# A change to a kernel

A Trainium2 kernel in raw Bass. Each change is traced through the code before it is run; then its result is given, and at the end why.

## The inputs

From the reference program:

~~~python
D_MODEL = 1024
BATCH = 1
SEQ = 512
DEPTH = 2
GRID_W = 64
CTX_LEN = 256
HEAD_DIM = 64
NA_HEADS = 4
NA_ROWS = 8
NA_COLS = 16
MLA_HEADS = 4
MLA_Q_LORA = 256
MLA_KV_LORA = 192
MLA_NOPE = 64
MLA_ROPE = 32
MLA_V = 64
SG_GROUPS = 4
SG_CHUNK = 128
SG_WIDTH = 256
GQA_HEADS = 4
GQA_KV_HEADS = 2
N_BRANCH = 4
BRANCH_WIDTH = 256
FFN_DIM = 2816
CONV_WIDTH = 3
Q_BLOCK = 128
ROPE_THETA = 10000.0
EPS = 1e-6
NEG_INF = -1e30
NA_IN = 3 * NA_HEADS * HEAD_DIM
MLA_IN = MLA_Q_LORA + MLA_KV_LORA + MLA_ROPE
SG_IN = 2 * SG_WIDTH
GQA_IN = (GQA_HEADS + 2 * GQA_KV_HEADS) * HEAD_DIM
IN_WIDTH = NA_IN + MLA_IN + SG_IN + GQA_IN
kernel_name = "hybrid_natten_mla_gmlp_gqa_diffusion_block"
~~~

The reference program's inputs, by name, type and shape:

~~~text
x: float32 [1, 512, 1024]
c: float32 [1, 1024]
ctx: float32 [1, 256, 1024]
c_ctx: float32 [1024]
w_ada: float32 [2, 1024, 6144]
b_ada: float32 [2, 6144]
w_in: float32 [2, 1024, 2272]
na_q_norm: float32 [2, 64]
na_k_norm: float32 [2, 64]
na_rpb: float32 [2, 4, 15, 31]
mla_cq_norm: float32 [2, 256]
mla_ckv_norm: float32 [2, 192]
mla_w_uq: float32 [2, 256, 384]
mla_w_ukv: float32 [2, 192, 512]
mla_q_norm: float32 [2, 96]
mla_k_norm: float32 [2, 96]
sg_v_norm: float32 [2, 256]
sg_w_s: float32 [2, 4, 128, 128]
sg_b_s: float32 [2, 4, 128]
gqa_q_norm: float32 [2, 64]
gqa_k_norm: float32 [2, 64]
w_branch: float32 [2, 4, 256, 1024]
w_gate: float32 [2, 4, 1024, 1024]
b_gate: float32 [2, 4, 1024]
w_out: float32 [2, 1024, 1024]
w_up: float32 [2, 1024, 5632]
conv_w: float32 [2, 3, 5632]
conv_b: float32 [2, 5632]
w_down: float32 [2, 2816, 1024]
~~~

## The kernel

This version passes the check below. Parts that the changes do not touch are left out, as marked.

~~~python
from contextlib import ExitStack
import concourse.bass as bass
from concourse import mybir
F32 = mybir.dt.float32
F32R = mybir.dt.float32r
ALU = mybir.AluOpType
ACT = mybir.ActivationFunctionType
AX = mybir.AxisListType
P = 128
D = 1024
KT = D // P
SEQ, CTX = 512, 256
T = SEQ + CTX
# ... lines 14 to 16 left out
NHEAD = 4
# ... lines 18 to 23 left out
NAW = 896
# ... lines 25 to 50 left out
scores s_cross s_tab s_top s_max s_exp s_rinv s_tr s_pt s_pu s_pv s_out s_mul s_hi s_lo
# ... lines 52 to 64 left out
def mod_tiles(l):
    return (ADA_T, 2) if l < DEPTH - 1 else (ADA_T - ADA_1, 1)
def segs(w):
    return [(0, SEQ), (SEQ, CTX)] if w == T else [(0, SEQ)]
def halves(w):
    return [(SEQ, CTX), (0, SEQ)] if w == T else [(0, SEQ // 2), (SEQ // 2, SEQ // 2)]
def stream(s0):
    return 1 if s0 >= SEQ else 0
class Unit:
    def __init__(self, kind, pair, heads, q0, keys, table):
        self.kind, self.pair, self.heads, self.q0, self.keys, self.table = kind, pair, heads, q0, keys, table
        self.n = sum(n for _, n in keys)
        self.groups = [(a, min(a + 4, 2 * self.n // P)) for a in range(0, 2 * self.n // P, 4)]
        self.stores = 2 if kind == "gs" else 1
    def column(self, c):
        for k0, n in self.keys:
            if c < n:
                return k0 + c, n - c
            c -= n
def units(l):
    out = []
    for kind in ("mla", "gs", "na"):
        for p, heads in enumerate(((0, 3), (1, 2)) if kind == "gs" else ((0, 1), (2, 3))):
            for j in range(SEQ // P):
                if kind == "na":
                    k0, n, tc = NA_WIN[j]
                    out.append(Unit(kind, p, heads, j * P, [(SEQ, CTX), (k0, n)], tc))
                else:
                    out.append(Unit(kind, p, heads, j * P, [(0, T)], None))
            if width(l) == T:
                for j in range(CTX // P):
                    out.append(Unit(kind, p, heads, SEQ + j * P, [(SEQ, CTX)], None))
    return out
def units_until(kind, l):
    return max(u for u, x in enumerate(units(l)) if x.kind == kind) + 1
def stores_before(us, u):
# ... lines 101 to 106 stand in the diff
    return sum(on_dve(x, g) == dve for x in us[:u] for g in range(len(x.groups)))
def bank_turns(us):
    turns = []
    for u, x in enumerate(us):
        turns += [("tr", u, g) for g in range(len(x.groups))]
        if u:
            turns.append(("out", u - 1, 0))
    return turns + [("out", len(us) - 1, 0)]
class Tile:
    def __init__(self, name, visit, w, last=True, rows=P):
        self.name, self.visit, self.w, self.last, self.rows = name, visit, w, last, rows
def in_tiles(l):
    w = width(l)
    return [Tile("ckv0", 0, T), Tile("ckv1", 1, T, rows=96), Tile("gk", 2, T), Tile("cq0", 3, w), Tile("cq1", 4, w),
            Tile("gq0", 5, w), Tile("gq1", 6, w), Tile("uk0", 7, T, last=False), Tile("uk1", 7, T), Tile("nk0", 8, T),
            Tile("nk1", 9, T), Tile("uq0", 12, w, last=False), Tile("uq1", 12, w), Tile("nq0", 13, w),
            Tile("nq1", 14, w), Tile("uq2", 15, w, last=False), Tile("uq3", 15, w)]
def turn(t):
    return t if t <= 10 else t + 2
NV_TURNS = (11, 12)
class Item:
    def __init__(self, to, src, rows, w, gain, idx=0, rope=None, z=None):
        self.to, self.src, self.rows, self.w, self.gain, self.idx, self.rope = to, src, rows, w, gain, idx, rope
        self.z = len(src) if z is None else z
def items(l):
    w = width(l)
    at = {x.name: t for t, x in enumerate(in_tiles(l))}
    def mk(h):
        return Item("mk", [(at["uk%d" % h], 0, P, M_64)], (0, P), T, C_MK2, 2 * h, z=2)
    def mq(h):
        return Item("mq", [(at["uq%d" % h], 0, P, M_MLA)], (0, P), w, C_MQ, h, rope=2)
    def gq(t):
        return Item("gq", [(at["gq%d" % t], 0, P, M_64)], (0, P), w, C_GQ, t, rope=0)
    def nq(t):
        return Item("nq", [(at["nq%d" % t], 0, P, M_64)], (0, P), w, C_NAQ, t, z=len(segs(w)))
    def nk(t):
        return Item("nk", [(at["nk%d" % t], 0, P, M_64)], (0, P), T, C_NAK, t, z=2)
    return [Item("ckv", [(at["ckv0"], 0, P, M_192), (at["ckv1"], 0, HD, M_192)], (0, P), T, C_CKV),
            Item("kr", [(at["ckv1"], 64, 96, M_MLA)], (64, 96), T, C_MK, rope=2),
            Item("gk", [(at["gk"], 0, P, M_64)], (0, P), T, C_GK, 0, rope=0),
            Item("cq", [(at["cq0"], 0, P, M_256), (at["cq1"], 0, P, M_256)], (0, P), w, C_CQ),
            gq(0), gq(1), mk(0), mk(1), nk(0), nk(1), mq(0), mq(1), nq(0), nq(1), mq(2), mq(3)]
def events():
    g, s = (lambda t: ("gemm", t)), (lambda i: ("stat", i))
    return [g(0), g(1), s(0), g(2), s(1), g(3), s(2), g(4), s(3), g(5), s(4), g(6), g(7), g(8), s(5), s(6), g(9),
            s(7), g(10), s(8), s(9), ("values", 0), g(11), g(12), s(10), s(11), g(13), s(12), g(14), g(15), g(16),
            s(13), s(14), ("gates", 0), s(15)]
def z_after(its, i):
    return sum(x.z for x in its[:i + 1])
def last_item(its, t):
    return max(i for i, x in enumerate(its) if any(src[0] == t for src in x.src))
def in_counts(l):
    its = items(l)
    n_rope = sum(i.rope is not None for i in its)
    return dict(sq=sum(len(i.src) for i in its), ss=len(its), y0=len(its), y_sq=len(its), newton=2 * len(its),
                in_raw=len(in_tiles(l)), in_zn=sum(i.z for i in its), in_hi=4, in_lo=4, rope_shuf=n_rope,
                rope_step=3 * n_rope, kr_copy=3, sub_gemm=3, nv_copy=4, nv_tr=2, nv_store=2, tok_copy=3, sg_u=2, sg_act=1,
                sg_sq=width(l) // P, sg_y0=1, sg_step=4, sg_vn=width(l) // P, sg_mix=2, sg_add=2, sg_o=2, sg_hi=2,
                sg_lo=2)
# ... lines 166 to 172 stand in the diff
    return dict(sq=KT + 2, sq_sum=KT - 1, out_half=2, ss=2, y0=2, y_sq=2, newton=4, norm_u=2 * KT, norm_hi=2 * KT,
                norm_lo=2 * KT)
def first_norm_counts():
    return dict(sq=KT, y0=1, y_sq=1, newton=2, norm_u=2 * KT, norm_hi=2 * KT, norm_lo=2 * KT)
FIRST_LOADS = (("scale", 0), ("scale", 1), ("x", 0), ("scale", 2), ("x", 1), ("scale", 3), ("x", 2), ("scale", 4),
               ("x", 3), ("scale", 5), ("scale", 6), ("scale", 7), ("shift", 0), ("w", 0), ("shift", 1), ("w", 1),
               ("shift", 2), ("shift", 3), ("shift", 4), ("shift", 5), ("shift", 6), ("shift", 7))
SHIFT_BATCHES = ((0, 2), (2, 4), (4, 8))
def shift_batch(j):
    return next(b for b, (j0, j1) in enumerate(SHIFT_BATCHES) if j < j1)
E7_BEHIND = {T: 4, SEQ: 2}
SPLIT_BEHIND = {T: 1, SEQ: 0}
MERGE_COUNTS = dict(sub_gemm=3 * KT, br_copy=NBR * KT, gate_sig=NBR * KT, gate_mul=NBR * KT,
                    gate_add=(NBR - 1) * KT, y_hi=KT, y_lo=KT)
def up_counts(w, n):
    return dict(up_lin=2 * n, up_tap=(2 * len(segs(w)) - 1) * 2 * n, up_conv=2 * n, up_act=n, up_mul=n, up_hi=n,
                up_lo=n)
def hybrid_backbone_kernel(nc, x_in, cc_in, cb_in, w_ada, w_mod, w_all, par, sg_gain, sg_ws, sg_bs, bias_na, mask_na,
                           adab_in, mats_in, rope_in, out):
    x_spill = nc.dram_tensor("x_spill", (P, KT * T), F32, kind="Internal").ap()
    es = ExitStack()
    with es:
        def sb(name, shape, dt=F32):
            return es.enter_context(nc.sbuf_tensor(name, shape, dt))
        def sem(name):
            return es.enter_context(nc.semaphore(name))
        XY = sb("XY", [P, KT * T])
        H_hi, H_lo = sb("H_hi", [P, KT, T], F32R), sb("H_lo", [P, KT, T], F32R)
        f_at = -(-nc.sbuf_base // 32) * 32
        F_hi, F_lo = sb("F_hi", [P, KT, T], F32R), sb("F_lo", [P, KT, T], F32R)
        FA = nc.alloc_sbuf_tensor_at("FA", [P, 2 * KT, T], F32, offset=f_at)
        W_st = sb("W_st", [P, 2, BW])
        W_hi, W_lo = sb("W_hi", [P, 2, BW], F32R), sb("W_lo", [P, 2, BW], F32R)
        RA = sb("RA", [P, 7680])
        TM = sb("TM", [P, 5, T])
        PAR, MOD = sb("PAR", [P, N_PAR]), sb("MOD", [P, 2, ADA_T + ADA_1])
# ... lines 209 to 212 left out
        SM = sb("SM", [P, 64])
        PS = es.enter_context(nc.psum_tensor("PS", [P, 4096], F32))
        X3 = XY[:, :].rearrange("p (k t) -> p k t", k=KT)
        TAB = XY[:, 0:NHEAD * NAW].rearrange("p (h n) -> p h n", h=NHEAD)
# ... lines 217 to 264 left out
        EPSB = SM[:, 63:64]
        def f_store(f, ft, r0, r1, q0, kind):
            if kind == "na" and q0 < SEQ:
                return f[r0:r1, ft, 0:SEQ].rearrange("p (r c) -> p c r", c=GRID_W)[:, q0 // 8:q0 // 8 + 16, :]
            return f[r0:r1, ft, q0:q0 + P]
        def score_set(u, n):
            at = set_at(u)
            return PS[:, at:at + 2 * T].rearrange("p (h t) -> p h t", h=2)[:, :, 0:n]
        def set_at(u):
            return 1536 * ((u + 1) % 2)
        def f_pairs(f, unit, o):
            kind = unit.kind
            if kind == "gs":
                spots = [(HD * (h % 2), HD * (h % 2) + HD, 6 + h // 2) for h in unit.heads]
            else:
                spots = [(0, P, (2 if kind == "mla" else 0) + unit.pair)]
            return [(f_store(f, ft, r0, r1, unit.q0, kind), o_part(o, r0, r1, unit.q0, kind)) for r0, r1, ft in spots]
        def o_part(o, r0, r1, q0, kind):
            o = o[r0:r1, :]
            return o.rearrange("p (c r) -> p c r", r=8) if kind == "na" and q0 < SEQ else o
        def operands(kind, h):
            if kind == "mla":
                return MQ[h][0:MLA_K, :], MK[h][0:MLA_K, :], MV, HD * h
            r = HD * (h % 2)
            if kind == "na":
# ... lines 290 to 303 left out
        S = {n: sem(n) for n in SIGNALS}
# ... lines 305 to 330 left out
        def _(sp):
# ... lines 332 to 349 left out
            for l in range(DEPTH):
                b0 = B_LAYER * l
                for v, stored in enumerate(IN_BLOCKS):
                    if b0 + v >= 2:
                        load(b0 + v, (b0 + v) % 2, B_LAYER_STORED * l + stored)
                for v, stored in enumerate(MERGE_HEAD):
# ... lines 356 to 368 left out
        def _(pool):
            done_rope = [0]
            def rotate(l):
                tt = nc.gpsimd.tensor_tensor
                for it in items(l):
                    if it.rope is None:
                        continue
# ... lines 376 to 383 left out
                    tt(dl, dl, s, ALU.add).then_inc(S["rope_step"], 1)
# ... lines 385 to 401 left out
            for l in range(DEPTH):
# ... lines 403 to 419 left out
                pool.dma_start(TAB, bias_na[l]).then_inc(S["bias_loaded"], 16)
# ... lines 421 to 423 left out
                for h in range(NHEAD):
                    if l == DEPTH - 1:
                        pool.wait_ge(S["scores"], units_done + units_until("gs", l) - 2 + h)
                    nc.gpsimd.tensor_tensor(TAB[:, h, :], TAB[:, h, :], MASK, ALU.add).then_inc(S["mask_step"], 1)
# ... lines 428 to 441 left out
        def _(pe):
# ... lines 443 to 450 left out
            def gemm(pi, w, slot, terms):
                n = len(terms)
                for s0, sn in segs(w)[::-1] if pi % 2 else segs(w):
                    for k, (c, r, m, hi, lo) in enumerate(terms):
                        for q, (x, y) in enumerate(((W_hi, hi), (W_hi, lo), (W_lo, hi))):
# ... lines 456 to 458 left out
            def gemm_k(pi, w, slot, k, n, hi, lo):
                for s0, sn in segs(w):
                    for q, (x, y) in enumerate(((W_hi, hi), (W_hi, lo), (W_lo, hi))):
# ... lines 462 to 464 left out
            def two_early_tiles(w, b, p):
                n_hi, n_lo = base["norm_hi"] - 2 * KT, base["norm_lo"] - 2 * KT
                for h, (s0, sn) in enumerate(halves(w)):
                    lag = KT if h == 0 else 3
                    for step in range(KT + lag):
                        for t, k in ((0, step), (1, step - lag)):
                            if not 0 <= k < KT:
                                continue
# ... lines 473 to 477 left out
                            for q, (x, y) in enumerate(((W_hi, H_hi), (W_hi, H_lo), (W_lo, H_hi))):
# ... lines 479 to 486 left out
            def f_terms(cols, first, rows=(P, P), m=P):
                return [(c, rows[k % 2], m, F_hi[:, first + k, :], F_lo[:, first + k, :]) for k, c in enumerate(cols)]
# ... lines 489 to 512 left out
            def first_norm():
# ... lines 514 to 528 left out
                for step in range(KT + 2):
                    for t, k in ((1, step - 2), (0, step)):
                        if not 0 <= k < KT:
                            continue
# ... lines 533 to 546 left out
            def statistic(its, i):
                it = its[i]
                c = sum(len(x.src) for x in its[:i])
# ... lines 550 to 552 left out
                for s0, sn in segs(it.w):
                    for q, (_, r0, r1, mat) in enumerate(it.src):
# ... lines 555 to 557 left out
            def in_stage(l, ph):
# ... lines 559 to 567 left out
                def part(pi, w, slot, terms, k0, k1):
                    for k in range(k0, k1):
                        c, r, m, hi, lo = terms[k]
                        for s0, sn in segs(w):
                            for q, (x, y) in enumerate(((W_hi, hi), (W_hi, lo), (W_lo, hi))):
# ... lines 573 to 584 left out
                def value_tiles(due):
                    for p in NV_TURNS:
                        free_pair(p)
                    for g in range(2):
                        b = b0 + V_NV + g
                        have_block(b)
                        for m in range(2):
                            for kk in range(4):
                                k = 4 * g + kk
                                c = 256 * kk + P * m
                                for s0, sn in segs(T):
                                    for q, (x, y) in enumerate(((W_hi, H_hi), (W_hi, H_lo), (W_lo, H_hi))):
# ... lines 597 to 601 left out
                def with_statistics(p, x, terms, due):
                    k = 0
                    for n, i in enumerate(due):
# ... lines 605 to 611 left out
                for what, t in events()[2:]:
                    if what == "stat":
                        due.append(t)
                        continue
# ... lines 616 to 633 left out
                def nv_transposes(at, tbs):
                    for n, (tb, m) in enumerate((tb, m) for tb in tbs for m in range(2)):
# ... lines 636 to 668 left out
                for tb in range(6):
                    o = PS[:, 1536 + 256 * tb:1536 + 256 * tb + 256]
                    for k, r in enumerate((P, HD)):
# ... lines 672 to 690 left out
            def attention(l):
                us, turns = units(l), bank_turns(units(l))
                def chunk(u, i, c, n):
                    q, k, *_ = operands(us[u].kind, us[u].heads[i])
# ... lines 695 to 697 left out
                def scores(u):
                    wait(pe, "s_exp", base["s_exp"] + 2 * (u - 1) if u >= 2 else 0)
                    n = us[u].n
                    if us[u].kind == "mla":
# ... lines 702 to 714 left out
                    ins.then_inc(S["scores"], 1)
                def my_bank(*turn):
                    t = turns.index(turn)
                    if t >= 2:
# ... lines 719 to 721 left out
                        else:
                            dve = on_dve(us[u], g)
                            n = copies_before(us, u, dve) + sum(on_dve(us[u], x) == dve for x in range(g + 1))
                            pe.wait_ge(S["s_pu" if dve else "s_pt"], base["s_pu" if dve else "s_pt"] + n)
                    return bank(6 + t % 2)
                def transposes(u, g):
                    first, stop = us[u].groups[g]
                    nk = us[u].n // P
                    pe.wait_ge(S["s_exp"], base["s_exp"] + 2 * u + (2 if stop > nk else 1))
# ... lines 731 to 735 left out
                    ins.then_inc(S["s_tr"], 1)
                def values(u):
                    b = my_bank("out", u, 0)
                    wait(pe, "s_pt", base["s_pt"] + copies_before(us, u + 1, False))
                    wait(pe, "s_pu", base["s_pu"] + copies_before(us, u + 1, True))
                    pe.wait_ge(S["s_rinv"], base["s_rinv"] + u + 1)
                    nk = us[u].n // P
                    for t in range(nk):
                        kt = us[u].column(P * t)[0] // P
                        for i, h in enumerate(us[u].heads):
                            _, _, v, c = operands(us[u].kind, h)
# ... lines 747 to 749 left out
                    for i, h in enumerate(us[u].heads):
                        o0, e = HD * (h % 2), 44 + 2 * (u % 2) + i
                        ins = mm(b[o0:o0 + HD, P:2 * P], SM[:, e:e + 1].to_broadcast([P, HD]), MT[:, M_ID, :],
# ... lines 753 to 755 left out
                pe.wait_ge(S["rope_step"], base["rope_step"] + 3 * sum(x.rope is not None for x in items(l)))
                pe.wait_ge(S["kr_copy"], base["kr_copy"] + 3)
                pe.wait_ge(S["tok_copy"], base["tok_copy"] + 3)
                scores(0)
                pe.wait_ge(S["sg_add"], base["sg_add"] + 1)
                scores(1)
                pe.wait_ge(S["sg_add"], base["sg_add"] + 2)
                for u in range(len(us)):
                    for g in range(len(us[u].groups)):
                        if g == min(2, len(us[u].groups) - 1) and u + 2 < len(us):
                            scores(u + 2)
# ... lines 767 to 772 left out
            def merge(l, ph):
# ... lines 774 to 784 left out
                def body(i, _):
                    for u in range(2):
                        b = b0 + (NBR + 1) * u
                        if first(i) and u == 0:
# ... lines 789 to 794 left out
                            continue
# ... lines 796 to 801 left out
            def out_tiles(w, k_tiles, free, made, pair_read, tail=False):
# ... lines 803 to 815 left out
                def body(i, _):
                    for u in range(2):
                        if first(i):
                            continue
# ... lines 820 to 828 left out
                for h, (s0, sn) in enumerate(halves(w)):
                    for t in (KT - 2, KT - 1):
# ... lines 831 to 833 left out
                        for k in range(k_tiles):
                            for q, (x, y) in enumerate(((W_hi, F_hi), (W_hi, F_lo), (W_lo, F_hi))):
# ... lines 836 to 843 left out
            def ffn(l):
                w = width(l)
                for g, n in enumerate(GROUPS):
# ... lines 847 to 849 left out
                    def body(i, _):
                        for u in range(4):
                            if first(i) and g == 0 and u < 2:
                                continue
# ... lines 854 to 881 left out
        def _(act):
# ... lines 883 to 912 left out
            def load_root_table():
                op(SM[:, 57:58], EPSB, ACT.Abs_reciprocal_sqrt)
            def first_norm():
# ... lines 916 to 929 left out
                for k in range(KT):
                    for h, (s0, sn) in enumerate(halves(T)):
# ... lines 932 to 939 left out
            def in_stage(l, ph):
# ... lines 941 to 944 left out
                def square(t):
                    nonlocal squares
                    for i, (tile, r0, r1, _) in ((i, src) for i, it in enumerate(its) for src in it.src):
                        if tile != t:
                            continue
                        if squares >= 2:
                            users = [m for m, it in enumerate(its) for _ in it.src]
# ... lines 952 to 956 left out
                def compressed_hi(i):
                    nonlocal n_hi
                    for q, (tile, s0, s1, _) in enumerate(its[i].src):
# ... lines 960 to 963 left out
                later = behind_root = None
                for what, t in events():
                    if what == "values":
# ... lines 967 to 974 left out
                        continue
                    if what == "gates":
# ... lines 977 to 980 left out
                        continue
                    if what == "gemm":
# ... lines 983 to 1007 left out
                        if later is not None:
                            compressed_hi(later)
                            later = None
# ... lines 1011 to 1014 left out
                        continue
# ... lines 1016 to 1026 left out
                    if it.to == "cq" and l:
                        later = t
                    elif it.to in ("cq", "ckv"):
                        compressed_hi(t)
                    if behind_root is not None:
                        square(behind_root)
                        used(0, 0, b0 + tiles[behind_root].visit)
                        behind_root = None
                def store_nv(n, tbs):
                    act.wait_ge(S["nv_tr"], base["nv_tr"] + n + 1)
                    op(NV[:, tbs[0]:tbs[1], :].rearrange("p a b -> p (a b)"),
                       PS[:, 3072:3072 + 256 * (tbs[1] - tbs[0])], ACT.Copy).then_inc(S["nv_store"], 1)
                used(0, 0, b0 + V_TOK)
                store_nv(0, (0, 4))
                used(0, 0, b0 + V_TOK + 1)
                used(0, 0, b0 + V_TOK + 2)
                store_nv(1, (4, 6))
                act.wait_ge(S["block_done"], b0 + V_TOK + 4)
                op(GV[:, :, :], BANKS[:, :, 0:P], ACT.Copy).then_inc(S["tok_copy"], 1)
                act.wait_ge(S["in_zn"], base["in_zn"] + z_after(its, 99))
                op(SV[:, 0:w // P, :], BANKS[:, 0:w // P, P:P + 256], ACT.Gelu_apprx_tanh).then_inc(S["tok_copy"], 1)
                op(SU[:, 0, 0:w], SU[:, 0, 0:w], ACT.Gelu_apprx_tanh).then_inc(S["sg_act"], 1)
                used(0, 0, b0 + V_TOK + 3)
                n_ch = w // P
                act.wait_ge(S["tok_copy"], base["tok_copy"] + 2)
                for n in range(n_ch):
                    op(TM[:, n // 3, 256 * (n % 3):256 * (n % 3) + 256], SV[:, n, :], ACT.Square,
                       accum_out=SM[:, n:n + 1]).then_inc(S["sg_sq"], 1)
                act.wait_ge(S["sg_sq"], base["sg_sq"] + n_ch)
                op(SM[:, 8:8 + n_ch], SM[:, 0:n_ch], ACT.Abs_reciprocal_sqrt, scale=1.0 / 256, bias=EPSB
                   ).then_inc(S["sg_y0"], 1)
                act.wait_ge(S["block_done"], b0 + V_SU1 + 1)
                op(SU[:, 1, 0:w], pair(3, w), ACT.Gelu_apprx_tanh).then_inc(S["sg_u"], 1)
                act.wait_ge(S["block_done"], b0 + V_MV + 1)
                op(MV[:, :, :].rearrange("p a b -> p (a b)"), PS[:, 1536:3072], ACT.Copy).then_inc(S["tok_copy"], 1)
                done[0] = b0 + B_IN
            def attention(l):
# ... lines 1064 to 1070 stand in the diff
                       accum_out=SM[:, 40 + e:41 + e]).then_inc(S["s_exp"], 1)
                def store_hi(u):
                    act.wait_ge(S["s_mul"], base["s_mul"] + u + 1)
                    for o, x in f_pairs(F_hi, us[u], OUT[:, 0:P]):
                        op(o, x, ACT.Copy).then_inc(S["s_hi"], 1)
                def copy_pt(u, g):
                    first, stop = us[u].groups[g]
                    act.wait_ge(S["s_tr"], base["s_tr"] + groups_before(us, u) + g + 1)
                    wait(act, "s_pv", base["s_pv"] + u - 1 if u >= 2 else 0)
                    op(PT[u % 2][:, P * first:P * stop], bank(6 + turns.index(("tr", u, g)) % 2)[:, 0:P * (stop - first)],
                       ACT.Copy).then_inc(S["s_pt"], 1)
# ... lines 1082 to 1087 stand in the diff
                        store_hi(u - 2)
                    if u + 1 < len(us):
                        exp(u + 1, 0)
                    if u >= 2 and later:
                        store_hi(u - 2)
                    if len(us[u].groups) > 1 and not on_dve(us[u], 1):
                        copy_pt(u, 1)
                    if u + 1 < len(us):
                        exp(u + 1, 1)
                    for g in range(2, len(us[u].groups)):
                        copy_pt(u, g)
                    if u == 0:
                        for g in range(2):
                            act.wait_ge(S["sg_o"], base["sg_o"] + g + 1)
                            op(F_hi[:, 4 + g, 0:w], SU[:, g, 0:w], ACT.Copy).then_inc(S["sg_hi"], 1)
                        used(0, 0, done[0] - 2)
                        used(0, 0, done[0] - 1)
                store_hi(len(us) - 2)
                store_hi(len(us) - 1)
                base.advance(**in_counts(l))
                base.advance(**att_counts(l))
            def merge(l, ph):
                begin(act, ph, "pe", "dve")
                w, b0 = width(l), done[0]
                def silu_c(c):
                    act.wait_ge(cb_loaded[c], 16 * (1 + l * (c == 0)))
                    op(CB[c], CB[c], ACT.Silu).then_inc(S["cb_silu"], 1)
                silu_c(0)
                def split_y(k):
                    act.wait_ge(S["gate_add"], base["gate_add"] + 3 * (k + 1))
                    op(F_hi[:, k, 0:w], X3[:, k, 0:w], ACT.Copy).then_inc(S["y_hi"], 1)
                def copies(i, u, b):
                    for r in range(NBR):
                        if r < NBR - 1:
                            act.wait_ge(S["sub_gemm"], i * 6 + (base["sub_gemm"] + 3 * u + r + 1))
                        else:
# ... lines 1124 to 1136 left out
                def body(i, last):
                    for u in range(2):
                        b = b0 + (NBR + 1) * u
                        if first(i) and u == 0:
# ... lines 1141 to 1147 left out
                            continue
# ... lines 1149 to 1161 left out
            def out_tiles(w, name, last_phase=False, tail=None, reloads=0):
                b0 = done[0]
                def body(i, final):
                    for u in range(2):
                        early = tail is not None
                        if early:
                            used(i, 2, b0 + u)
                        if tail is not None:
# ... lines 1170 to 1174 left out
                if tail is None:
# ... lines 1176 to 1205 left out
            def ffn(l, ph):
                w = width(l)
                for g, n in enumerate(GROUPS):
                    begin(act, ph + 2 * g, "pe", "dve")
                    b0, t0 = done[0], sum(GROUPS[:g])
# ... lines 1211 to 1257 left out
        def _(dve):
# ... lines 1259 to 1273 left out
            def newton(r0, r1, w, n, ss, y, t):
# ... lines 1275 to 1278 left out
                stt(t, m, EPS, t, ALU.add, ALU.mult).then_inc(S["newton"], 1)
                dve.wait_ge(S["newton"], b + 1)
                stt(t, t, -3.0, y, ALU.add, ALU.mult).then_inc(S["newton"], 1)
                dve.wait_ge(S["newton"], b + 2)
            n_mod = [0]
            def one_plus_scale(c):
                m = MOD[:, :, c:c + KT]
                nc.vector.tensor_scalar(m, m, 1.0, -0.5, ALU.add, ALU.mult).then_inc(S["mod_step"], 1)
# ... lines 1287 to 1296 left out
            def scale_sums(j):
                dve.wait_ge(scale_loaded[j], 16)
                for c in range(2):
# ... lines 1300 to 1302 left out
                    nc.vector.tensor_tensor_reduce(SCALE_P, SCALE_W[j], CB[c], 1.0, 0.0, ALU.mult, ALU.add,
                                                   MOD[:, c, SC1 + j:SC1 + j + 1]).then_inc(S["scale_acc"], 1)
            def scales(j0, j1):
                dve.wait_ge(S["adab_loaded"], 16)
                dve.wait_ge(S["scale_acc"], 2 * j1)
                for c in range(2):
                    m = MOD[:, c, SC1 + j0:SC1 + j1]
                    tt(m, m, ADAB[:, SC1 + j0:SC1 + j1], ALU.add).then_inc(S["mod_step"], 1)
# ... lines 1311 to 1313 left out
                nc.vector.tensor_scalar(m, m, 1.0, -0.5, ALU.add, ALU.mult).then_inc(S["mod_step"], 1)
                n_mod[0] += 1
                dve.wait_ge(S["mod_step"], n_mod[0])
            def shifts(b):
# ... lines 1318 to 1320 left out
                for c in range(2):
                    m = MOD[:, c, SH1 + j0:SH1 + j1]
                    tt(m, v[:, c, :], ADAB[:, SH1 + j0:SH1 + j1], ALU.add).then_inc(S["sh_add"], 1)
                dve.wait_ge(S["sh_add"], 2 * b + 2)
            def root(w, h):
# ... lines 1326 to 1330 left out
                stt(t, m, EPS, t, ALU.add, ALU.mult).then_inc(S["newton"], 1)
                dve.wait_ge(S["newton"], b + 1)
                stt(t, t, -3.0, y, ALU.add, ALU.mult).then_inc(S["newton"], 1)
# ... lines 1334 to 1340 left out
            def low(w, h, k, sh):
                s0, sn = halves(w)[h]
                dve.wait_ge(S["norm_hi"], base["norm_hi"] + KT * h + k + 1)
                stt(H_lo[:, k, s0:s0 + sn], NU[k % 3][:, s0:s0 + sn], MOD[:, stream(s0), sh + k:sh + k + 1],
                    H_hi[:, k, s0:s0 + sn].bitcast(F32), ALU.add, ALU.subtract).then_inc(S["norm_lo"], 1)
            def first_norm():
# ... lines 1347 to 1349 left out
                nc.vector.tensor_reduce(SH_SUM, MT[:, M_ID, :].rearrange("p (g m) -> p m g", g=4)[:, 0:2, :], AX.X,
                                        ALU.add).then_inc(S["sh_sum"], 1)
# ... lines 1352 to 1356 left out
                stt(NRT, m, EPS, NRT, ALU.add, ALU.mult).then_inc(S["newton"], 1)
                dve.wait_ge(S["newton"], 1)
                stt(NRT, NRT, -3.0, NY0, ALU.add, ALU.mult).then_inc(S["newton"], 1)
# ... lines 1360 to 1368 left out
                def low(k):
                    for h, (s0, sn) in enumerate(halves(T)):
                        dve.wait_ge(S["norm_hi"], 2 * k + h + 1)
                        stt(H_lo[:, k, s0:s0 + sn], NU[k % 3][:, s0:s0 + sn],
                            MOD[:, stream(s0), SH1 + k:SH1 + k + 1], H_hi[:, k, s0:s0 + sn].bitcast(F32),
                            ALU.add, ALU.subtract).then_inc(S["norm_lo"], 1)
# ... lines 1375 to 1392 left out
            def in_stage(l, ph):
# ... lines 1394 to 1403 left out
                order, later = events(), None
                if l:
                    nq1 = order.index(("gemm", next(t for t, x in enumerate(tiles) if x.name == "nq1")))
# ... lines 1407 to 1409 left out
                for what, t in order:
                    if what == "values":
                        used(0, 0, b0 + V_NV)
                        used(0, 0, b0 + V_NV + 1)
                        continue
                    if what == "gates":
                        used(0, 0, b0 + V_SU0)
                        continue
                    if what == "gemm":
                        if tiles[t].last:
                            used(0, 0, b0 + tiles[t].visit)
                        if later is not None:
                            compressed_lo(later)
                            later = None
                        continue
# ... lines 1425 to 1427 left out
                    for q, (tile, s0, s1, _) in enumerate(it.src):
# ... lines 1429 to 1451 left out
                    if it.to == "cq" and l:
                        later = t
                    elif it.to in ("cq", "ckv"):
                        compressed_lo(t)
                    if it.rope is not None:
                        dve.wait_ge(S["in_zn"], base["in_zn"] + z)
                        dl, s = rope_operands(it)
                        wait(dve, "rope_step", base["rope_step"] + 3 * n_rope)
                        nc.vector.stream_shuffle(s, dl, ROT_MLA if it.rope else ROT_GQA).then_inc(S["rope_shuf"], 1)
                        n_rope += 1
                for v in range(V_TOK, V_TOK + 4):
                    used(0, 0, b0 + v)
                n_ch = w // P
                c = [base["sg_step"]]
                ms, y, t = SM[:, 0:n_ch], SM[:, 8:8 + n_ch], SM[:, 16:16 + n_ch]
                def step(ins):
                    ins.then_inc(S["sg_step"], 1)
                    c[0] += 1
                    dve.wait_ge(S["sg_step"], c[0])
                dve.wait_ge(S["sg_loaded"], 48 * (l + 1))
                dve.wait_ge(S["sg_y0"], base["sg_y0"] + 1)
                step(nc.vector.tensor_scalar(ms, ms, 1.0 / 256, EPS, ALU.mult, ALU.add))
                step(tt(t, ms, y, ALU.mult))
                step(stt(t, t, -0.5, y, ALU.mult, ALU.mult))
                step(stt(t, t, 1.5, y, ALU.add, ALU.mult))
                for n in range(n_ch):
                    stt(SV[:, n, :], SV[:, n, :], SM[:, 16 + n:17 + n], SGG, ALU.mult, ALU.mult
                        ).then_inc(S["sg_vn"], 1)
                for g in range(2):
                    dve.wait_ge(S["sg_mix"], base["sg_mix"] + g + 1)
                    o, u = SGO[:, 0:w], SU[:, g, 0:w]
                    if g == 0:
                        dve.wait_ge(S["sg_act"], base["sg_act"] + 1)
                    else:
                        dve.wait_ge(S["sg_u"], base["sg_u"] + 2)
                    wait(dve, "sg_o", base["sg_o"] + g)
                    tt(o.rearrange("p (n q) -> p n q", q=P), pair(3 * g, w).rearrange("p (n q) -> p n q", q=P),
                       SGB[:, g:g + 1, :].to_broadcast([P, n_ch, P]), ALU.add).then_inc(S["sg_add"], 1)
                    dve.wait_ge(S["sg_add"], base["sg_add"] + g + 1)
                    tt(u, o, u, ALU.mult).then_inc(S["sg_o"], 1)
# ... lines 1492 to 1513 stand in the diff
                    first, stop = us[u].groups[g]
                    dve.wait_ge(S["s_tr"], base["s_tr"] + groups_before(us, u) + g + 1)
                    wait(dve, "s_pv", base["s_pv"] + u - 1 if u >= 2 else 0)
                    nc.vector.tensor_copy(PT[u % 2][:, P * first:P * stop],
                                          bank(6 + turns.index(("tr", u, g)) % 2)[:, 0:P * (stop - first)]
                                          ).then_inc(S["s_pu"], 1)
                def inverse(u):
                    e = 2 * (u % 2)
                    dve.wait_ge(S["s_exp"], base["s_exp"] + 2 * u + 2)
                    wait(dve, "s_pv", base["s_pv"] + u - 1 if u >= 2 else 0)
                    nc.vector.reciprocal(SM[:, 44 + e:46 + e], SM[:, 40 + e:42 + e]).then_inc(S["s_rinv"], 1)
                def scaled(u):
                    b = bank(6 + turns.index(("out", u, 0)) % 2)
                    dve.wait_ge(S["s_pv"], base["s_pv"] + u + 1)
                    wait(dve, "s_lo", base["s_lo"] + stores_before(us, u))
                    nc.vector.tensor_copy(OUT, b[:, 0:2 * P]).then_inc(S["s_out"], 1)
                    dve.wait_ge(S["s_out"], base["s_out"] + u + 1)
                    tt(OUT[:, 0:P], OUT[:, 0:P], OUT_R, ALU.mult).then_inc(S["s_mul"], 1)
                def store_lo(u):
                    dve.wait_ge(S["s_hi"], base["s_hi"] + stores_before(us, u + 1))
                    for (lo, x), (hi, _) in zip(f_pairs(F_lo, us[u], OUT[:, 0:P]),
                                                f_pairs(F_hi, us[u], OUT[:, 0:P])):
                        sub(lo, x, hi).then_inc(S["s_lo"], 1)
                maximum(0)
                maximum(1)
                for u in range(len(us)):
# ... lines 1540 to 1554 stand in the diff
                            sub(F_lo[:, 4 + g, 0:w], SU[:, g, 0:w], F_hi[:, 4 + g, 0:w]).then_inc(S["sg_lo"], 1)
                        used(0, 0, done[0] - 2)
                        used(0, 0, done[0] - 1)
                store_lo(len(us) - 2)
                scaled(len(us) - 1)
                store_lo(len(us) - 1)
                base.advance(**in_counts(l))
                base.advance(**att_counts(l))
            def merge(l, ph):
                begin(dve, ph, "pe", "act")
                w, b0 = width(l), done[0]
                n_mod_tiles, streams = mod_tiles(l)
                per = 2 * n_mod_tiles // KT
                def mod_tile(i, s):
                    dve.wait_ge(mod_loaded[s % 2], i * (8 * per) + (8 * ADA_T * l + 16 * (s // 2 + 1)))
                    for c in range(streams):
                        if first(i) and s == 0:
                            dve.wait_ge(S["cb_silu"], 2 * l + c + 3)
                        wait(dve, "mod_acc", i * (per * streams) + (2 * ADA_T * l + streams * s + c))
                        if s == 0:
                            wait(dve, "mod_fold", i * streams + KT * l)
                        k = per * c + s
                        nc.vector.tensor_tensor_reduce(MOD_P, MOD_W[s % 2], CB[c], 1.0, 0.0, ALU.mult, ALU.add,
                                                       MOD_ACC[:, k:k + 1]).then_inc(S["mod_acc"], 1)
                def fold(i):
                    dve.wait_ge(S["mod_acc"], i * (per * streams) + (2 * ADA_T * l + streams * per))
                    for c in range(streams):
                        tt(MOD[:, c, bass.ds(i * per + ADA_1, per)], MOD_ACC[:, per * c:per * (c + 1)],
                           ADAB[:, bass.ds(i * per + (ADA_T * l + ADA_1), per)], ALU.add).then_inc(S["mod_fold"], 1)
                def split_y(k):
                    dve.wait_ge(S["y_hi"], base["y_hi"] + k + 1)
                    sub(F_lo[:, k, 0:w], X3[:, k, 0:w], F_hi[:, k, 0:w]).then_inc(S["y_lo"], 1)
                def body(i, last):
                    for u in range(2):
                        b = b0 + (NBR + 1) * u
                        y = XY[:, bass.ds(i * (2 * T) + u * T, w)]
# ... lines 1591 to 1595 left out
                        for r in range(NBR):
# ... lines 1597 to 1603 left out
                            if r:
# ... lines 1605 to 1607 left out
                                tt(y, y, t, ALU.add).then_inc(S["gate_add"], 1)
# ... lines 1609 to 1624 left out
            def out_tiles(w, gate, name, last_phase=False, tail=None, reloads=0):
                b0 = done[0]
                def body(i, final):
                    for u in range(2):
                        early = tail is not None
# ... lines 1630 to 1636 left out
                        for c, (s0, sn) in enumerate(segs(w)):
                            x = XY[:, bass.ds(i * (2 * T) + (u * T + s0), sn)]
                            ins = stt(x, pair(u)[:, s0:s0 + sn], MOD[:, c, bass.ds(i * 2 + (gate + u), 1)], x,
                                      ALU.mult, ALU.add)
                        ins.then_inc(S[name], 1)
                        if tail is not None and u == 0 and not first(i):
                            dve.wait_ge(S["sq"], i * 2 + (base["sq"] + 1))
                            dve.wait_ge(S["sq_sum"], i * 2 + (base["sq_sum"] - 1))
                            tt(TT[:, 0:w], TT[:, 0:w], SQ[0][:, 0:w], ALU.add).then_inc(S["sq_sum"], 1)
                        if tail is not None and u == 1:
                            dve.wait_ge(S["sq"], i * 2 + (base["sq"] + 2))
                            if first(i):
                                tt(TT[:, 0:w], SQ[0][:, 0:w], SQ[1][:, 0:w], ALU.add).then_inc(S["sq_sum"], 1)
                            else:
                                dve.wait_ge(S["sq_sum"], i * 2 + base["sq_sum"])
                                tt(TT[:, 0:w], TT[:, 0:w], SQ[1][:, 0:w], ALU.add).then_inc(S["sq_sum"], 1)
                        if not early:
                            used(i, 2, b0 + u, stop=final and last_phase)
                if tail is None:
# ... lines 1656 to 1661 left out
                def residual(t, h):
# ... lines 1663 to 1668 left out
                    stt(x, pair(t % 2)[:, s0:s0 + sn], MOD[:, stream(s0), gate + t:gate + t + 1], x, ALU.mult, ALU.add
                        ).then_inc(S[name], 1)
                def seventh_square(h):
# ... lines 1672 to 1674 left out
                    tt(TT[:, s0:s0 + sn], TT[:, s0:s0 + sn], SQ[0][:, s0:s0 + sn], ALU.add).then_inc(S["sq_sum"], 1)
# ... lines 1676 to 1702 left out
            def ffn(l, ph):
                w = width(l)
                taps = 2 * len(segs(w)) - 1
                for g, n in enumerate(GROUPS):
                    begin(dve, ph + 2 * g, "pe", "act")
                    b0, t0 = done[0], sum(GROUPS[:g])
                    def body(i, _):
                        for u in range(4):
# ... lines 1711 to 1716 left out
                            for s0, sn in segs(w):
                                e = s0 + sn
                                for cw, oo, ii in ((C_W0, (s0 + 1, e), (s0, e - 1)), (C_W2, (s0, e - 1), (s0 + 1, e))):
                                    ins = stt(o[:, oo[0]:oo[1]], ps[:, ii[0]:ii[1]],
                                              PAR[:, bass.ds(i * 2 + (cw + col), 1)], o[:, oo[0]:oo[1]],
                                              ALU.mult, ALU.add)
# ... lines 1723 to 1764 left out
def kernel(**inputs):
# ... lines 1766 to 1796 left out
    for l in range(DEPTH):
# ... lines 1798 to 1836 left out
        for i, c in enumerate((C_W0, C_W1, C_W2)):
# ... lines 1838 to 1853 left out
    for e, (first, dim, rows) in enumerate(((0, HD, P), (64, 32, 96))):
# ... lines 1855 to 1862 left out
    arrays = dict(x_in=x_in, cc_in=cc_in, cb_in=cb_in, w_ada=w_ada, w_mod=w_mod, w_all=np.stack(blocks), par=np.stack(pars),
# ... lines 1864 to 1867 left out
    for name in arrays:
        arrays[name] = np.ascontiguousarray(arrays[name], dtype=f)
        args[name] = nc.dram_tensor(name, arrays[name].shape, F32, kind="ExternalInput").ap()
    out = nc.dram_tensor("out", (P, KT, SEQ), F32, kind="ExternalOutput").ap()
# ... lines 1872 to 1874 left out
~~~

## The check

Each version is built for the chip and then run in the instruction-level simulator with its race detector on. The run must end, and the outputs must be finite and agree with the reference within bounds. A version can fail by a data race, a semaphore race, a deadlock, NaN or inf, wrong values, a read of memory that it has not written, or a refusal by the build. The simulator fills memory that was never written with NaN and refuses most reads of bytes that still belong to an earlier tile.

## Change 1, to the kernel above

~~~diff
--- before.py
+++ after.py
@@ -101,6 +101,10 @@
     return sum(x.stores for x in us[:u])
 def groups_before(us, u):
     return sum(len(x.groups) for x in us[:u])
+def by_head(x):
+    return x.table is None and x.n == T
+def maxima_before(us, u):
+    return sum(2 if by_head(x) else 1 for x in us[:u])
 def on_dve(x, g):
     return x.kind != "na" and g == 1
 def copies_before(us, u, dve):
@@ -166,7 +170,7 @@
 def att_counts(l):
     us = units(l)
     n, g, tables = len(us), groups_before(us, len(us)), sum(x.table is not None for x in us)
-    return dict(scores=n, s_max=n, s_exp=2 * n, s_rinv=n, s_tr=g, s_pt=copies_before(us, n, False),
+    return dict(scores=n, s_max=maxima_before(us, n), s_exp=2 * n, s_rinv=n, s_tr=g, s_pt=copies_before(us, n, False),
                 s_pu=copies_before(us, n, True), s_pv=n, s_out=n, s_mul=n, s_hi=stores_before(us, n),
                 s_lo=stores_before(us, n), s_tab=2 * tables, s_top=tables)
 def norm_counts():
@@ -1064,7 +1068,7 @@
                 us, turns, w = units(l), bank_turns(units(l)), width(l)
                 def exp(u, i):
                     n, e = us[u].n, 2 * (u % 2) + i
-                    act.wait_ge(S["s_max"], base["s_max"] + u + 1)
+                    act.wait_ge(S["s_max"], base["s_max"] + maxima_before(us, u) + (i + 1 if by_head(us[u]) else 1))
                     if u >= 2:
                         act.wait_ge(S["s_tr"], base["s_tr"] + groups_before(us, u - 1))
                     op(PB[u % 2][i][:, 0:n], score_set(u, n)[:, i, :], ACT.Exp, bias=SM[:, 32 + e:33 + e],
@@ -1082,6 +1086,12 @@
                 exp(0, 0)
                 exp(0, 1)
                 for u in range(len(us)):
+                    if len(us[u].groups) == 1 and u + 1 < len(us):
+                        exp(u + 1, 0)
+                        exp(u + 1, 1)
+                        store_hi(u - 2)
+                        copy_pt(u, 0)
+                        continue
                     copy_pt(u, 0)
                     later = us[u].kind != "na"
                     if u >= 2 and not later:
@@ -1492,22 +1502,37 @@
                 done[0] = b0 + B_IN
             def attention(l):
                 us, turns, w, n_tab = units(l), bank_turns(units(l)), width(l), [0]
-                def maximum(u):
+                def maximum_of(u, i):
+                    e = 32 + 2 * (u % 2) + i
+                    nc.vector.tensor_reduce(SM[:, e:e + 1], score_set(u, T)[:, i, :], AX.X, ALU.max, negate=True
+                                            ).then_inc(S["s_max"], 1)
+                def with_table(u, i):
+                    x = us[u]
+                    m, h = x.keys[1][1], x.heads[i]
+                    s = score_set(u, x.n)[:, i, CTX:CTX + m]
+                    nc.vector.tensor_tensor_reduce(s, TAB[:, h, x.table:x.table + m], s, 1.0, SM[:, 48 + i:49 + i],
+                                                   ALU.add, ALU.max, SM[:, 50 + i:51 + i]).then_inc(S["s_tab"], 1)
+                def maximum(u, between=None):
                     x, e = us[u], 2 * (u % 2)
                     dve.wait_ge(S["scores"], base["scores"] + u + 1)
+                    if by_head(x):
+                        maximum_of(u, 0)
+                        if between is not None:
+                            scaled(between)
+                        maximum_of(u, 1)
+                        return
                     if x.table is None:
                         nc.vector.tensor_reduce(SM[:, 32 + e:34 + e], score_set(u, x.n), AX.X, ALU.max, negate=True
                                                 ).then_inc(S["s_max"], 1)
                         return
                     dve.wait_ge(S["mask_step"], NHEAD * l + max(x.heads) + 1)
-                    m = x.keys[1][1]
                     nc.vector.tensor_reduce(SM[:, 48:50], score_set(u, CTX), AX.X, ALU.max).then_inc(S["s_top"], 1)
                     n_tab[0] += 1
                     dve.wait_ge(S["s_top"], base["s_top"] + n_tab[0])
-                    for i, h in enumerate(x.heads):
-                        s = score_set(u, x.n)[:, i, CTX:CTX + m]
-                        nc.vector.tensor_tensor_reduce(s, TAB[:, h, x.table:x.table + m], s, 1.0, SM[:, 48 + i:49 + i],
-                                                       ALU.add, ALU.max, SM[:, 50 + i:51 + i]).then_inc(S["s_tab"], 1)
+                    with_table(u, 0)
+                    if between is not None:
+                        scaled(between)
+                    with_table(u, 1)
                     dve.wait_ge(S["s_tab"], base["s_tab"] + 2 * n_tab[0])
                     nc.vector.tensor_scalar_mul(SM[:, 32 + e:34 + e], SM[:, 50:52], -1.0).then_inc(S["s_max"], 1)
                 def copy_pt(u, g):
@@ -1540,15 +1565,21 @@
                     inverse(u)
                     if len(us[u].groups) > 1 and on_dve(us[u], 1):
                         copy_pt(u, 1)
-                    later = us[u].kind != "na"
-                    if u >= 2 and not later:
-                        store_lo(u - 2)
-                    if u + 2 < len(us):
-                        maximum(u + 2)
-                    if u >= 2 and later:
-                        store_lo(u - 2)
-                    if u:
-                        scaled(u - 1)
+                    parted = u + 2 < len(us) and (by_head(us[u + 2]) or us[u + 2].table is not None)
+                    if u and parted:
+                        if u >= 2:
+                            store_lo(u - 2)
+                        maximum(u + 2, between=u - 1)
+                    else:
+                        later = us[u].kind != "na"
+                        if u >= 2 and not later:
+                            store_lo(u - 2)
+                        if u + 2 < len(us):
+                            maximum(u + 2)
+                        if u >= 2 and later:
+                            store_lo(u - 2)
+                        if u:
+                            scaled(u - 1)
                     if u == 0:
                         for g in range(2):
                             dve.wait_ge(S["sg_hi"], base["sg_hi"] + g + 1)
~~~

### Trace

1. The diff, hunk by hunk.
- Hunk 1: `by_head` (no table, `n == T`); `maxima_before` counts 2 or 1 per unit.
- Hunk 2: the layer total of `s_max` becomes `maxima_before(us, n)`.
- Hunk 3: the `s_max` wait of `exp(u, i)` is per head.
- Hunk 4: ScalarE, for one-group units: `exp(u+1, 0)`, `exp(u+1, 1)`, `store_hi(u-2)`, `copy_pt(u, 0)`, `continue`. Touches PB, SM 40:44, F_hi, PT, banks 6 and 7.
- Hunk 5: VectorE `maximum` splits per head, with `scaled(between)` in the middle. Touches SM 32:36 and 48:52, the score sets, OUT.
- Hunk 6: when `parted`, `store_lo(u-2)` precedes `maximum(u+2, between=u-1)`.

2. Units. `width` is left out; `mod_tiles` and `units` imply T for layer 0 and SEQ for layer 1. Layer 0 has 36 units: mla 0-3, 6-9, gs 12-15, 18-21 (n=768, `by_head`, 3 groups), context units 4, 5, 10, 11, 16, 17, 22, 23, 28, 29, 34, 35 (n=256, one group), na 24-27, 30-33 (table). `NA_WIN` is left out; n exceeds 256, so na units have at least two groups. Layer 1 has 16 `by_head` units and 8 na units, and hunk 4 never runs there.

3. Counts of `s_max`. `exp(0,0)` waits 1, `exp(0,1)` 2, unit 3 waits 7 and 8, unit 4 waits 9, unit 5 waits 10, unit 6 waits 11 and 12. VectorE increments in that order from one queue. Totals: 32+20=52 and 32+8=40, matching the increments issued.

4. Do ScalarE and VectorE now share a bank? `exp(u,0)` reads head 0 after one increment, while `maximum_of(u, 1)` reads head 1 with no wait on `s_exp`. `score_set` takes `PS[:, at:at + 2 * T].rearrange("p (h t) -> p h t", h=2)`, so head i starts at column `at + 768*i`. A bank is 512 fp32 columns.
- Even u: `set_at` = 1536. Head 0 is 1536..2303: bank 3 and the first half of bank 4. Head 1 is 2304..3071: the second half of bank 4 and bank 5.
- Odd u: `set_at` = 0. Head 0 is 0..767 (banks 0, 1), head 1 is 768..1535 (banks 1, 2).
Both operands span all 128 partitions, so the middle bank is shared in every quadrant.

5. Is the pair ordered? At u=0, VectorE issues `maximum(0)` with `between=None`: `maximum_of(0,0)`, then `maximum_of(0,1)` directly. ScalarE issues `exp(0,0)` with `s_max >= base+1`, met when the first reduce completes. The second reduce waits on nothing from ScalarE, and `exp(0,0)` waits on nothing that follows the second reduce; the `s_tr` wait applies only for `u >= 2`. Formerly `s_max >= u+1` meant that VectorE had finished both heads. The Trainium skill, "PSUM — Partial Sum Buffer", states that any two engines on one bank and quadrant at once collide, reads against reads and disjoint columns included, and that colliding reads return wrong data. Finding: ScalarE's read of bank 4 (columns 2048..2303) and VectorE's read of bank 4 (2304..2559) have no ordering. Both are 768 elements long and become ready at the same event.

6. Does `scaled(between)` order it later? On trip u, `scaled(u-1)` waits `s_pv >= u` and `s_lo`. `values(u-1)` waits on ScalarE copies of unit u-1, and `s_lo` follows `store_hi(u-2)`. Both precede `exp(u+2, 0)`, which ScalarE issues on trip u+1. So `maximum_of(u+2, 1)` stays unordered against `exp(u+2, 0)` for each `by_head` unit; the gap only shifts timing.

7. Other PSUM neighbours. Before `maximum(1)`, TensorE's `scores(1)` writes banks 0-2 while unit 0 is read in banks 3-5: disjoint. `scores(u+2)` waits `s_exp >= 2(u+1)`, which includes `exp(u,1)`, itself behind `maximum_of(u,1)`. For table units `s_max` is still incremented only after `s_tab` reaches `2 * n_tab[0]`, so both `with_table` writes precede either exp.

8. SM 32:36. `maximum_of(u+2, i)` overwrites the bias of `exp(u, i)`. It waits `scores >= u+3`, and `scores(u+2)` waited for both exps of u. Closed through that chain. `s_top` and `s_tab` waits keep SM 48:52 ordered, and `scaled` touches neither. The `[P, 1]` output and the `[P, 768]` PSUM input are single-PSUM-input fp32 operands, legal for VectorE.

9. OUT. `scaled(u-1)` overwrites OUT after `s_lo >= stores_before(us, u-1)`, which covers `store_lo(u-2)`. In the parted branch that store is issued first; it waits `s_hi` for `store_hi(u-2)`. For u=1, the count is 0 and nothing was stored earlier. For u=0 the else branch runs `maximum(2)` whole.

10. Deadlock in the parted branch? `store_lo(u-2)` needs `store_hi(u-2)`, on ScalarE trip u after `copy_pt(u,0)` and `exp(u+1,0)`. That exp needs `maximum(u+1)`, issued on VectorE trip u-1. `store_hi(u-2)` needs `scaled(u-2)`, also trip u-1. `scaled(u-1)` needs `values(u-1)`; its placement in the TensorE loop is left out, and `bank_turns` puts it after the transposes of u. Those need ScalarE copies of u and VectorE `copy_pt(u,1)`, issued earlier on the trip. ScalarE reaches `copy_pt(u,2)` after `exp(u+1,1)`, which is already enabled. No cycle appears.

11. Hunk 4 at u=4. `exp(5,0)` and `exp(5,1)` wait `s_max >= 10` (`maximum(5)`, trip 3) and `s_tr` through unit 3. `maximum(5)` needs `scores(5)`, issued on TensorE trip 3 at g=2 after exps of 3. `store_hi(2)` needs `scaled(2)`, issued on trip 3 after `maximum(5)`; it needs `values(2)`, whose bank turn waits for ScalarE copies of unit 3, all issued on trip 3. At u=5, `exp(6,1)` needs `maximum_of(6,1)`, behind `scaled(3)` on VectorE trip 4. `values(3)` has turn ("out",3); two turns back is ("out",2). It needs `transposes(4,0)` issued, not `copy_pt(4,0)`, and that copy is on trip 4 anyway. At u=23, `exp(24,·)` needs `maximum(24)` with `scaled(21)`, from trip 22, on the same pattern. u=35 takes the old path. The smallest u here is 4, so `store_hi(u-2)` has a valid index.

12. The sums SM 40:44. `exp(u+1,i)` overwrites what `inverse(u-1)` reads. It waits for `maximum(u+1)`, issued after `inverse(u-1)` on VectorE trip u-1; the Trainium skill, "PSUM — Partial Sum Buffer", gives VectorE's queue as strict FIFO. `maximum_of` keeps that position, with `s_max` incremented on completion of the later instruction. PB reuse is held by the `s_tr` wait for unit u-1.

13. Weighing. Counts agree, no wait cycle was found, and no new name reads unwritten bytes. The one fault is in steps 4 and 5: ScalarE and VectorE read bank 4 with no semaphore between them, first at unit 0 of layer 0 and again for every `by_head` unit. The missing order holds on every schedule, and at unit 0 the two reads start together. The remaining doubt is whether the simulator's detector reports a read against a read at disjoint columns. The forecast is a PSUM bank conflict, reported as a data race.

Verdict before the run: it fails with a data race (chance of passing: 35 in 100).

### Result

The version failed with a data race.

~~~text
PsumBankConflict: PSUM bank conflict (core 0): Activation READ(PS) and the earlier DVE READ(PS) both use PSUM bank 4, partitions 0-31, and nothing orders them: the earlier instruction is DVE instruction #191 and engine Activation is only synchronized with DVE instructions through #190.
Prior Instruction I-14690 : DVE TensorReduce out=[dt.float32@SM_set+33:[[64, 128], [1, 1]]] in=[dt.float32@PS_set+2304:[[4096, 128], [1, 768]]] op=AluOpType.max axis=AxisListType.X negate=True  update:S[s_max]++1
Current Instruction I-10995 : ACT Activation wait:S[s_max]>=1 out=[dt.float32@XY_set+3840:[[6144, 128], [1, 768]], dt.float32@SM_set+40:[[64, 128], [1, 1]]] in=[dt.float32@PS_set+1536:[[4096, 128], [1, 768]], dt.float32@SM_set+32:[[64, 128], [1, 1]], 1, 0] func=ActivationFunctionType.Exp  update:S[s_exp]++1
~~~

## Trying a fix

Steps 4 and 5 found this: the Activation at PS+1536 waits for s_max>=1, while DVE #191 at PS+2304 also reads bank 4. `maximum_of(u, 1)` must wait for `exp(u, 0)`; a two-count wait in `exp` would undo the per-head start.

~~~diff
--- before.py
+++ after.py
@@ -1520,4 +1520,5 @@
                         if between is not None:
                             scaled(between)
+                        dve.wait_ge(S["s_exp"], base["s_exp"] + 2 * u + 1)
                         maximum_of(u, 1)
                         return
~~~

The count 2u+1 is reached exactly by `exp(u, 0)`, so the middle bank passes from ScalarE to VectorE, and `exp(u, 1)` still follows the second maximum. The new risk is a deadlock: on trip u VectorE now waits for `exp(u+2, 0)` of ScalarE's trip u+1, behind `copy_pt(u+1, 0)`. The VectorE work which that needs, `copy_pt(u, 1)`, `inverse(u-1)` and the earlier `scaled` calls, is issued before the wait. Left-out TensorE lines leave some doubt. Chance of passing: 83 in 100.

The patched version passed the check.

The run confirms that the added wait orders the pair and ends without a deadlock; the patched version was not run on a chip. This cures the fault and keeps the early start of head 0. It gives up any overlap of `maximum_of(u, 1)` with `exp(u, 0)`. The forecast's "behind `copy_pt(u+1, 0)`" is false where unit u+1 has one group: there hunk 4 issues `exp(u + 2, 0)` first.

## Why change 1 failed

The rule comes from the Trainium skill, "PSUM — Partial Sum Buffer": two engines must not use one bank and quadrant at once, even for two reads at disjoint columns. Before the change, one reduce covered both heads and its single increment released both exps.

A chip is exposed too: that page reports `PSUM_COLLISION` and wrong read data when such reads overlap. Whether they overlap depends on timing, since the Exp reaches bank 4 last and the reduce first; not run on a chip.

The trace in hindsight. Steps 4 and 5 decided it. The first result settles step 13's doubt: the detector reports a read against a read at disjoint columns.

Step 11 is false in "whose bank turn waits for ScalarE copies of unit 3". Two turns before ("out", 2, 0) stands ("tr", 3, 1), for which `on_dve` is true, so the wait is on VectorE's copy through `s_pu`. Step 10's "after `copy_pt(u,0)` and `exp(u+1,0)`" is false for some trips: on one-group trips hunk 4 puts `store_hi(u-2)` before `copy_pt(u, 0)`, and on trips of na units with a table it stands before `exp(u + 1, 0)`. Also in step 10, no transpose of unit u needs VectorE's `copy_pt(u,1)`: on a three-group mla or gs trip it is the bank turn of `values(u-1)` that waits for that copy.

Step 2 rested on the left-out `width` and `NA_WIN`; steps 10 and 11 on the left-out placement of `values` and the "out" branch of `my_bank`. Step 13's "start together" was a guess about timing. Its "read bank 4" is false for odd units: by step 4 their shared bank is bank 1. The patched version showed no second fault.

To carry over. When a wait on a PSUM reader is loosened from per tile to per slice, convert each slice's columns to banks of 512 fp32. Slices that share a bank and quadrant need an order between the two engines, by one semaphore wait or a chain of them, even when both only read.
